# A change to a kernel

A Trainium2 kernel in Tile. Each change is traced through the code before it is run; then its result is given, and at the end why.

## The inputs

From the reference program:

~~~python
D_MODEL = 1024
BATCH = 1
SEQ = 256
DEPTH = 4
GRID_W = 64
CTX_LEN = 256
N_MIXERS = 3
N_A = (DEPTH + 2) // 3
N_B = (DEPTH + 1) // 3
N_C = DEPTH // 3
ALPHA = (2.0 * DEPTH) ** 0.25
BETA_INIT = (8.0 * DEPTH) ** -0.25
D_FF = 4 * D_MODEL
EPS = 1e-6
LN_EPS = 1e-5
H_A = 8
DK_A = D_MODEL // H_A
DV_A = D_MODEL // H_A
KEY_A = H_A * DK_A
VAL_A = H_A * DV_A
CONV_CH_A = 2 * KEY_A + VAL_A
IN_A = CONV_CH_A + VAL_A + 4 * H_A
CONV_K = 5
CHUNK_A = 64
H_B = 8
DH_B = D_MODEL // (2 * H_B)
DV_B = 2 * DH_B
QK_B = 2 * H_B * DH_B
IN_B = 2 * QK_B + H_B * DV_B
Q_BLOCK = 128
ROPE_BASE = 10000.0
H_C = 4
DQK_C = D_MODEL // (2 * H_C)
DV_C = D_MODEL // H_C
QK_C = H_C * DQK_C
VAL_C = H_C * DV_C
IN_C = 2 * QK_C + 2 * VAL_C + 4 * H_C
CHUNK_C = 64
kernel_name = 'hybrid_gdn_diffattn_mlstm_deepnorm_dit'
~~~

The reference program's inputs, by name, type and shape:

~~~text
x: float32 [1, 256, 1024]
c: float32 [1, 1024]
ctx: float32 [1, 256, 1024]
c_ctx: float32 [1024]
w_mod: float32 [4, 1024, 6144]
b_mod: float32 [4, 6144]
ln_g: float32 [4, 2, 1024]
ln_b: float32 [4, 2, 1024]
w_in_a: float32 [2, 1024, 4128]
conv_a: float32 [2, 5, 3072]
a_log_a: float32 [2, 2, 8]
dt_bias_a: float32 [2, 2, 8]
norm_a: float32 [2, 128]
w_out_a: float32 [2, 1024, 1024]
w_in_b: float32 [1, 1024, 3072]
lam_b: float32 [1, 4, 64]
subln_b: float32 [1, 128]
w_out_b: float32 [1, 1024, 1024]
w_in_c: float32 [1, 1024, 3088]
gate_bias_c: float32 [1, 4, 4]
norm_c: float32 [1, 1024]
w_out_c: float32 [1, 1024, 1024]
w1: float32 [4, 1024, 4096]
w2: float32 [4, 4096, 1024]
~~~

## The kernel

This version passes the check below. Parts that the changes do not touch are left out, as marked.

~~~python
import math
from contextlib import ExitStack
import numpy as np
import concourse.bass as bass
import concourse.tile as tile
from concourse import mybir
from concourse._compat import with_exitstack
F32 = mybir.dt.float32
F32R = mybir.dt.float32r
I32 = mybir.dt.int32
AF = mybir.ActivationFunctionType
ALU = mybir.AluOpType
AX = mybir.AxisListType
P = 128
D = 1024
NT = 512
NS = 256
DEPTH = 4
ALPHA = (2.0 * DEPTH) ** 0.25
EPS = 1e-6
LN_EPS = 1e-5
LAM_INIT = 0.8 - 0.6 * math.exp(-0.3)
NEG = -1.0e30
LO, HI = slice(0, NT), slice(NT, 2 * NT)
CTX = slice(0, NS)
LAT = slice(NS, NT)
STREAM = (CTX, LAT)
BOTH = (0, 1)
WPRI = 300
# ... lines 30 to 35 stand in the diff
for _name, _w in (("b_mod", 4 * 48), ("ln_g", 64), ("ln_b", 64), ("conv", 240), ("norm_a", 2), ("a_log", 32),
                  ("dt_bias", 32), ("subln", 1), ("lam", 256), ("gate_bias", 16), ("norm_c", 8), ("c", 16)):
    OFF[_name] = _n
    _n += _w
NPAR = _n
COFF = {}
_n = 0
for _name in ("ident", "tri_f", "tri_b", "neg_f", "neg_b", "ones"):
# ... lines 44 to 46 left out
def c128(c):
    return slice(128 * c, 128 * c + 128)
def span(streams):
    return slice(0, NT) if len(streams) == 2 else STREAM[streams[0]]
class Net:
    def __init__(self, ctx, tc, ins, out, layers, dbg):
        self.tc, self.nc, self.ins, self.out, self.dbg = tc, tc.nc, ins, out, dbg
        self.layers = layers
        mk = lambda name, bufs, **k: ctx.enter_context(tc.tile_pool(name=name, bufs=bufs, **k))
        self.const = mk("const", 1)
        self.small = mk("small", 2)
        self.wp = mk("wp", 3)
# ... lines 59 to 61 left out
    def u(self, name, cols=1024):
        return self.up.tile([P, cols], F32, tag="u", name=name)
    def ps(self, name="psd", tag="d"):
        return self.psp.tile([P, NT], F32, tag=tag, name=name, bufs={"d": 3, "s": 3, "o": 2}[tag])
    def sm(self, name, n, bufs=2):
        return self.small.tile([P, n], F32, tag=name, name=name, bufs=bufs)
    def cst(self, name):
        return self.cons[:, COFF[name]:COFF[name] + 128]
    def par(self, name, i, n=1):
        return self.pars[:, OFF[name] + i:OFF[name] + i + n]
    def wblock(self, src, keep=False):
        nc = self.nc
        with self.tc.high_priority(offset=WPRI):
            raw = self.wp.tile([P, 1024], F32, tag="raw", name="raw", bufs=WRAW)
            nc.sync.dma_start(out=raw, in_=src)
            if keep:
                hi, lo = (self.u(n)[:, :].bitcast(F32R) for n in ("khi", "klo"))
            else:
                hi, lo = (self.wp.tile([P, 1024], F32R, tag=n, name=n, bufs=WHL)[:, :] for n in ("whi", "wlo"))
            nc.scalar.copy(hi, raw)
            nc.vector.tensor_tensor(out=lo, in0=raw, in1=hi.bitcast(F32), op=ALU.subtract)
        return hi, lo
    def dense(self, w, act, ps, streams=BOTH):
        nc = self.nc
        hi, lo = w
        c = span(streams)
        for k in range(8):
            rh, rl = act[k]
            s = c128(k)
            nc.tensor.matmul(ps[:, c], hi[:, s], rh[:, c], start=k == 0, stop=False)
            nc.tensor.matmul(ps[:, c], hi[:, s], rl[:, c], start=False, stop=False)
            nc.tensor.matmul(ps[:, c], lo[:, s], rh[:, c], start=False, stop=k == 7)
    def proj(self, src, act, streams=BOTH):
        ps = self.ps()
# ... lines 96 to 106 stand in the diff
        self.nc.vector.tensor_tensor(out=lo, in0=src, in1=hi.bitcast(F32), op=ALU.subtract)
    def new_act(self, nm, n=8):
        r = []
        for _ in range(n):
            t = self.u(nm)
            r.append((t[:, HI].bitcast(F32R), t[:, LO].bitcast(F32R)))
        return r
    def setup(self):
        nc = self.nc
        self.cons = self.const.tile([P, NCONST], F32, name="cons")
        self.pars = self.const.tile([P, NPAR], F32, name="pars")
        nc.scalar.dma_start(out=self.pars, in_=self.ins["params"])
        nc.scalar.dma_start(out=self.cons, in_=self.ins["consts"])
        c16 = self.par("c", 0, 16)
        th = self.sm("th", 16, 1)
        nc.scalar.activation(th, c16, AF.Tanh, scale=0.5)
        nc.vector.scalar_tensor_tensor(out=th, in0=th, scalar=1.0, in1=c16, op0=ALU.add, op1=ALU.mult)
        self.sil = self.const.tile([P, 8, 32], F32, name="sil")
# ... lines 125 to 130 stand in the diff
        for v in (LN_EPS, EPS):
            self.bias[v] = self.const.tile([P, 1], F32, name=f"bias{len(self.bias)}")
            nc.vector.memset(self.bias[v], v)
        def scaled(name, src, f):
            t = self.const.tile([P, src.shape[1]], F32, name=name)
            nc.vector.tensor_scalar(out=t, in0=src, scalar1=f, scalar2=None, op0=ALU.mult)
            return t
        self.lng = scaled("lng", self.par("ln_g", 0, 64), -0.5)
        self.lnag = scaled("lnag", self.par("ln_g", 0, 64), -0.5 * ALPHA)
        self.lnab = scaled("lnab", self.par("ln_b", 0, 64), ALPHA)
        self.convh = scaled("convh", self.par("conv", 0, 240), 0.5)
        self.normh = scaled("normh", self.par("norm_a", 0, 2), 0.5)
        self.normch = scaled("normch", self.par("norm_c", 0, 8), 0.5)
        self.gsub = scaled("gsub", self.par("subln", 0), 1.0 - LAM_INIT)
        self.mod = {}
        self.lag = []
    def later(self, n, f, *a):
        self.lag.append([n, f, a])
    def tick(self):
        now = [e for e in self.lag if e[0] <= 1]
        self.lag = [[n - 1, f, a] for n, f, a in self.lag if n > 1]
        for _, f, a in now:
            f(*a)
# ... lines 154 to 191 stand in the diff
            else:
                o = (li * 2 + lnk) * 8
                nc.vector.scalar_tensor_tensor(out=a[:, ss], in0=sc, scalar=1.0, in1=self.lng[:, o:o + 8], op0=ALU.add, op1=ALU.mult)
                nc.vector.scalar_tensor_tensor(out=b[:, ss], in0=sc, scalar=1.0, in1=self.par("ln_b", o, 8), op0=ALU.add, op1=ALU.mult)
                nc.vector.tensor_tensor(out=b[:, ss], in0=b[:, ss], in1=sh, op=ALU.add)
        return a, b
    def emit_h(self, m, b, s, aff, act):
        i = 8 * s + b
        c = STREAM[s]
        hi, lo = act[b]
        if b % 4 == 0:
            self.hf = self.u("hf")
        hf = self.hf[:, 256 * (b % 4):256 * (b % 4) + 256]
        self.nc.vector.tensor_scalar(out=hf, in0=m, scalar1=aff[0][:, i:i + 1], scalar2=aff[1][:, i:i + 1], op0=ALU.mult, op1=ALU.add)
        self.split(hf, hi[:, c], lo[:, c])
    def start_x(self, li):
        nc = self.nc
        xs = []
        for b in range(0, 8, 2):
# ... lines 211 to 222 stand in the diff
        c = span(streams)
        self.xa = []
        for b in range(0, 8, 2):
            t = self.u("xa")
            v = t.rearrange("p (b t) -> p b t", b=2)
            nc.gpsimd.dma_start(out=v[:, :, c], in_=(self.ins["x"] if first else self.spill)[:, b:b + 2, c])
            if first:
                nc.scalar.mul(v[:, :, c], v[:, :, c], ALPHA)
            self.xa += [t[:, LO], t[:, HI]]
    def residual(self, ps, li, j, b, s, acc=None):
        nc = self.nc
        c = STREAM[s]
        x = self.xa[b][:, c]
        nc.vector.scalar_tensor_tensor(out=x, in0=ps[:, c], scalar=self.mvec(li, s, j, b, 1), in1=x, op0=ALU.mult, op1=ALU.add)
        if acc is not None and b:
            nc.vector.tensor_tensor(out=acc, in0=self.xa[0][:, c] if b == 1 else acc, in1=x, op=ALU.add)
    def layer_norm(self, li, lnk, s, acc, aff, act, spill=None):
        nc = self.nc
        c = STREAM[s]
# ... lines 242 to 251 left out
        rt = self.u("rs", NT)
        r, t = rt[:, CTX], rt[:, LAT]
# ... lines 254 to 258 left out
        base = (li * 2 + lnk) * 8
        for b in range(8):
            x = xa[b][:, c]
            nc.vector.tensor_tensor(out=x, in0=x, in1=r, op=ALU.mult)
            if act is None:
                nc.vector.tensor_scalar(out=x, in0=x, scalar1=self.lng[:, base + b:base + b + 1], scalar2=self.par("ln_b", base + b),
                                        op0=ALU.mult, op1=ALU.add)
                nc.sync.dma_start(out=self.out[:, b], in_=x)
            else:
                self.emit_h(x, b, s, aff, act)
# ... lines 269 to 272 left out
    def out_norm(self, srcs, operand, li, gate, lnk, streams, aff, act, spill=None):
        kept = {}
        for s in streams:
            acc = self.u("acc", NS)
            for b in range(8):
                if b in kept:
                    w = kept[b]
                else:
                    w = self.wblock(srcs[b], keep=len(streams) == 2 and b < KEEP)
                    if len(streams) == 2 and b < KEEP:
                        kept[b] = w
                ps = self.ps()
                self.dense(w, operand, ps, (s,))
                self.residual(ps, li, gate, b, s, acc)
            self.layer_norm(li, lnk, s, acc, aff, act, spill)
    def rsqrt_small(self, x, n, name):
        nc = self.nc
        y, t, h = (self.sm(name + k, n) for k in "yth")
# ... lines 291 to 293 left out
        for _ in range(3):
# ... lines 295 to 297 left out
        return y
    def mlp(self, li, act, streams, aff, nact, spill):
        nc = self.nc
        cs = span(streams)
        for qt in range(4):
# ... lines 303 to 309 stand in the diff
                r = self.u("relu", NT)[:, cs]
                nc.scalar.activation(r, ps[:, cs], AF.Relu)
                nc.scalar.activation(r, r, AF.Square)
                self.split(r, hi[:, cs], lo[:, cs])
            if qt == 3:
                self.out_norm([self.ins["w2"][li, qt, b] for b in range(8)], u, li, 5, 1, streams, aff(), nact, spill)
                break
            for b in range(8):
                ps = self.proj(self.ins["w2"][li, qt, b], u, streams)
                for s in streams:
                    self.residual(ps, li, 5, b, s)
    def run(self):
        self.setup()
        L = self.layers
        act = self.start_x(L[0])
        for n, li in enumerate(L):
            last = n == len(L) - 1
# ... lines 327 to 335 stand in the diff
            w = self.ins[("w_out_a", "w_out_b", "w_out_c")[kind]]
# ... lines 337 to 352 stand in the diff
        nc = self.nc
        e, z, q = (self.sm(name + k, n, 1) for k in "ezq")
        nc.scalar.activation(e, x, AF.Abs)
        nc.scalar.activation(e, e, AF.Exp, scale=-1.0)
        nc.vector.tensor_scalar(out=z, in0=e, scalar1=2.0, scalar2=None, op0=ALU.add)
# ... lines 358 to 367 left out
    def gdn_gates(self, j, ps, G):
        nc = self.nc
        rows = self.u("grow", NT)
        nc.scalar.copy(rows[0:32, :], ps[0:32, :])
        tp = self.ps("gtp", "s")
        for c in range(4):
            nc.tensor.transpose(tp[:, 32 * c:32 * c + 32], rows[0:32, c128(c)], self.cst("ident")[0:32, 0:32])
        src = tp[:, 0:128].rearrange("p (c d w g h) -> p c w d g h", c=4, d=2, w=2, g=2)
        dgh = lambda t, c: t[:, 16 * c:16 * c + 16].rearrange("p (g d h) -> p d g h", g=2, d=2)
        nat = lambda n: self.par(n, 16 * j, 16).rearrange("p (d g h) -> p d g h", d=2, g=2)
        a, beta, g = self.sm("ga", 64, 1), self.sm("beta", 64, 1), self.sm("gg", 64, 1)
        yield
        for c in range(4):
            nc.vector.tensor_tensor(out=dgh(a, c), in0=src[:, c, 0], in1=nat("dt_bias"), op=ALU.add)
            nc.scalar.activation(dgh(beta, c), src[:, c, 1], AF.Tanh, scale=0.5)
        nc.vector.tensor_scalar(out=beta, in0=beta, scalar1=0.5, scalar2=0.5, op0=ALU.mult, op1=ALU.add)
        sp = self.softplus(a, 64, "gs")
        ea = self.sm("gea", 16, 1)
        nc.scalar.activation(dgh(ea, 0), nat("a_log"), AF.Exp)
        for c in range(4):
            cs = slice(16 * c, 16 * c + 16)
# ... lines 389 to 392 left out
        for d, tri in enumerate(("tri_f", "tri_b")):
            nc.tensor.matmul(dv(cp[:, 0:64], d), self.cst(tri), dv(g, d), start=True, stop=True)
        nc.tensor.matmul(cp[:, 64:128], self.cst("ones"), g, start=True, stop=True)
        gc, egl, edl, neg = (self.sm(n, 64, 1) for n in ("gc", "egl", "edl", "neg"))
# ... lines 397 to 404 left out
        nc.tensor.transpose(tp2[0:64, 0:128], gc, self.cst("ident"))
# ... lines 406 to 410 left out
    def conv_silu(self, j, blk, ps, out, streams):
        nc = self.nc
        cs, n = span(streams), len(streams)
# ... lines 414 to 419 left out
        for t in (0, 1, 3, 4):
            d = t - 2
            o = slice(max(0, -d), NS - max(0, d))
            i = slice(max(0, d), NS - max(0, -d))
# ... lines 424 to 429 left out
    def norms(self, src, chunks, dst, i, mul, add):
        nc = self.nc
        a, b = 128 * chunks[0], 128 * chunks[-1] + 128
        sq = self.u("nsq", NT)
        nc.scalar.activation(sq[:, a:b], src[:, a:b], AF.Square)
        ps = self.ps("nps", "s")
        for c in chunks:
            nc.tensor.matmul(ps[:, c:c + 1], sq[:, c128(c)], self.cst("ones")[:, 0:1], start=True, stop=True)
        nc.vector.tensor_scalar(out=dst.rearrange("p (c h) -> p c h", c=4)[:, chunks[0]:chunks[-1] + 1, i],
                                in0=ps[:, chunks[0]:chunks[-1] + 1], scalar1=mul, scalar2=add, op0=ALU.mult, op1=ALU.add)
    def gdn_inverse(self, bn):
# ... lines 441 to 444 left out
        sl = lambda n, s=32: slice(s * n, s * n + s)
        for d, b, q, lo in quad:
            for hf in range(2):
                nc.scalar.copy(cv[sl(q), 16 * lo + 8 * hf:16 * lo + 8 * hf + 8, :], bn[d][hf][sl(b), :, sl(b)])
# ... lines 449 to 458 left out
        for j in range(31):
            r, c = 31 - j, j + 1
            t3 = tmp[:, 0:r * c].rearrange("p (i c) -> p i c", i=r)
            nc.vector.tensor_tensor(out=t3, in0=G3[:, j + 1:32, j:j + 1].to_broadcast([P, r, c]),
                                    in1=W3[:, j:j + 1, 0:c].to_broadcast([P, r, c]), op=ALU.mult)
# ... lines 464 to 473 left out
        for d, b, q, lo in quad:
            pq, pb = sl(q), sl(b)
            for hf in range(2):
                nc.scalar.copy(bn[d][hf][pb, :, pb], R[d][pq, 16 * lo + 8 * hf:16 * lo + 8 * hf + 8, :])
            if b // 2 == d:
                nc.scalar.copy(T64[pb, :, 32 * (b % 2):32 * (b % 2) + 32], R[1 - d][pq, sl(lo, 16), :])
            elif b == 2 - d:
                nc.scalar.copy(T32[pb], R[1 - d][pq, sl(lo, 16), :])
# ... lines 482 to 487 left out
        qs = self.u("qs", NT)
# ... lines 489 to 502 left out
        for d, r, c in pairs:
            for hf in range(2):
                nc.scalar.copy(bn[d][hf][sl(r), :, sl(c)], x1v[sl(r), 8 * hf:8 * hf + 8])
# ... lines 506 to 508 left out
        H = (slice(0, 64), slice(64, 128))
        for hf in range(2):
            q2 = self.ps("q2", "s")
            q2v = b3(q2, 8)
            q2s = self.u("q2s", NT)
            q2sv = b3(q2s, 8)
            for i in range(8):
                for d in range(2):
                    nc.tensor.matmul(q2v[H[1 - d], i, :], bn[d][hf][H[d], i, H[1 - d]], T64[H[d], 8 * hf + i, :], start=True, stop=True)
# ... lines 518 to 526 left out
    def gdn_prep(self, g, G, st):
        nc = self.nc
        ss = st["ss"]
# ... lines 530 to 541 left out
    def gdn_chain(self, g, G, st, chunks):
# ... lines 543 to 549 left out
        for c in range(4):
            hf, m0 = c // 2, 4 * (c % 2)
# ... lines 552 to 560 left out
            for d in range(2):
                for h in range(4):
                    hh = c128(4 * d + h)
                    nc.vector.scalar_tensor_tensor(out=e[:, hh], in0=e[:, hh], scalar=col("gc", c, d, h),
                                                   in1=self.cst(("neg_f", "neg_b")[d]), op0=ALU.subtract, op1=ALU.min)
            nc.scalar.activation(e, e, AF.Exp)
            for d in range(2):
                if m0 == 0:
                    bn[d][hf] = t8("bn")
                    if c in chunks:
                        qkm[d][hf] = t8("qkm")
                for h in range(4):
                    i = (2 * c + d) * 4 + h
                    nc.vector.scalar_tensor_tensor(out=bn[d][hf][:, m0 + h, :], in0=kk[:, c128(h)], scalar=nb[:, i:i + 1],
                                                   in1=e[:, c128(4 * d + h)], op0=ALU.mult, op1=ALU.mult)
                if c in chunks:
                    nc.vector.tensor_tensor(out=qkm[d][hf][:, m0:m0 + 4, :], in0=qk.rearrange("p (h x) -> p h x", h=4),
# ... lines 578 to 580 left out
    def gc_row(self, G, c, g, d=None, out=None):
        r0, n = (8 * (2 * c + g), 8) if d is None else (8 * (2 * c + g) + 4 * d, 4)
        e = self.u("row") if out is None else out
        self.nc.gpsimd.dma_start(out=e.rearrange("p (x t) -> p x t", x=n),
                                 in_=G["drow"][r0:r0 + n, :].unsqueeze(0).to_broadcast([P, n, 128]))
# ... lines 586 to 600 left out
    def gdn_scan(self, g, j, G, st, chunks):
# ... lines 602 to 604 left out
        ms = self.sm("oms", 16)
        S, ops, seen, ob = [None, None], {}, {}, {}
        for s in range(4):
# ... lines 608 to 611 left out
            if s == 0:
                X = [[vR(h, cc[d]) for h in range(4)] for d in range(2)]
            else:
                kp = []
                for d in range(2):
# ... lines 617 to 619 left out
                    kp.append(p)
                xt = self.u("X")
                X = [[xt[:, c128(4 * d + h)] for h in range(4)] for d in range(2)]
                for d in range(2):
                    for h in range(4):
                        nc.vector.scalar_tensor_tensor(out=X[d][h], in0=kp[d][:, c128(h)], scalar=col("neg", cc[d], d, h),
                                                       in1=vR(h, cc[d]), op0=ALU.mult, op1=ALU.add)
            ys = []
            for d in range(2):
                c = cc[d]
                yp = self.ps("yp", "s")
                for h in range(4):
                    nc.tensor.matmul(yp[:, c128(h)], bn[d][c // 2][:, 4 * (c % 2) + h, :], X[d][h], start=True, stop=True)
# ... lines 633 to 641 left out
                ys.append(y)
# ... lines 643 to 682 left out
    def gdn_norm(self, sx, st, ms, o):
        nc = self.nc
        q8 = slice(8 * sx, 8 * sx + 8)
# ... lines 686 to 691 left out
    def gdn_gate(self, sx, j, st):
        nc = self.nc
        o = st["on"][sx]
        for h in range(4):
            if h % 2 == 0:
                tp = self.ps("otp", "s")
            for ci in range(2):
                nc.tensor.transpose(tp[:, c128(2 * (h % 2) + ci)], o[:, c128(4 * ci + h)], self.cst("ident"))
            z = st["z"][h][:, STREAM[sx]]
# ... lines 701 to 704 left out
            hi, lo = st["o"][h]
            self.split(z, hi[:, STREAM[sx]], lo[:, STREAM[sx]])
        yield
    def gdn(self, j, li, act, need):
        nc = self.nc
        streams = BOTH if need else (1,)
# ... lines 711 to 723 stand in the diff
            self.later(2, self.norms, t[:, LO], (0, 1, 2, 3), st["ss"], i, 1.0, EPS)
            if i == 3:
# ... lines 726 to 732 stand in the diff
        def v_job(g, i):
            st = sts[g]
            t = self.u("kv")
            st["kv"].append(t)
            ps = self.proj(src[j, 16 + 4 * g + i], act)
            v = self.conv_silu(j, 16 + 4 * g + i, ps, None, BOTH)
            self.later(2, natural, t, st, i, v)
        def natural(t, st, i, v):
            for half, m in ((0, st["kq"][i]), (1, v)):
                tp = self.ps("ktp", "s")
                for c in range(4):
                    nc.tensor.transpose(tp[:, c128(c)], m[:, c128(c)], self.cst("ident"))
# ... lines 745 to 749 left out
        def z_job(g, i):
            if i % 2 == 0:
                self.zt = self.u("z")
            t = self.zt[:, HI if i % 2 else LO]
            sts[g]["z"].append(t)
            ps = self.proj(src[j, 24 + 4 * g + i], act, streams)
            z = t[:, cs]
# ... lines 757 to 763 stand in the diff
        ns = len(streams)
        for i in range(3):
            k_job(0, i)
        self.weave([(k_job, 0, 3)] + jobs(q_job, 0), [gates], 1)
# ... lines 768 to 774 stand in the diff
        def step():
            while live:
                try:
                    next(live[0])
                    return
                except StopIteration:
                    live.pop(0)
        for w, (f, g, i) in enumerate(jobs):
            f(g, i)
            self.tick()
            for _ in range(n if w >= wait else 0):
                step()
        self.flush()
        while live:
            step()
    def v_block(self, src, act):
        nc = self.nc
        ws = [self.wblock(src[kp], keep=True) for kp in range(4)]
        for t in range(4):
            ps = self.ps()
            for k in range(8):
                hi, lo = ws[k // 2]
                w = slice(512 * (k % 2), 512 * (k % 2) + 512)
                nc.tensor.matmul(ps, act[k][0][:, c128(t)], hi[:, w], start=k == 0, stop=False)
                nc.tensor.matmul(ps, act[k][1][:, c128(t)], hi[:, w], start=False, stop=False)
                nc.tensor.matmul(ps, act[k][0][:, c128(t)], lo[:, w], start=False, stop=k == 7)
            yield t, ps
    def rope_evac(self, ps, out, rope, scale):
# ... lines 803 to 805 left out
        nc.vector.stream_shuffle(sw, ps[:, LAT], [(k + 16) % 32 for k in range(32)])
        nc.vector.scalar_tensor_tensor(out=out[:, LAT], in0=ps[:, LAT], scalar=scale, in1=rope[:, 0:NS], op0=ALU.mult, op1=ALU.mult)
        nc.vector.scalar_tensor_tensor(out=sw, in0=sw, scalar=scale, in1=rope[:, NS:2 * NS], op0=ALU.mult, op1=ALU.mult)
        nc.vector.tensor_tensor(out=out[:, LAT], in0=out[:, LAT], in1=sw, op=ALU.add)
    def att_scores(self, qk, nlam):
# ... lines 811 to 814 left out
        for qt in range(4):
            n = 256 if qt < 2 else 512
            e = ce[:, 512 * qt:512 * qt + 512] if qt < 2 else self.u("el")
            mx, z = self.sm("mx", 2, 4), self.sm("z2", 2, 4)
            for t in range(2):
                sp = self.ps("sp", "s")[:, 0:n]
                h = slice(64 * t, 64 * t + 64)
                nc.tensor.matmul(sp, q[h, c128(qt)], k[h, 0:n], start=True, stop=True)
                nc.vector.tensor_reduce(out=mx[:, t:t + 1], in_=sp, op=ALU.max, axis=AX.X, negate=True)
# ... lines 824 to 828 left out
            res.append(e[:, 0:n])
            yield res
    def att_values(self, h, res, v, o, ms):
        nc = self.nc
        aT = []
        for s in range(2):
            t = self.u("aT").rearrange("p (k q) -> p k q", q=NS)
            for q2 in range(2):
# ... lines 837 to 839 left out
                for kt in range(nk):
                    nc.tensor.transpose(tp[:, c128(kt)], e[:, c128(kt)], self.cst("ident"))
                nc.scalar.copy(t[:, 0:nk, c128(q2)], tp[:, 0:128 * nk].rearrange("p (k q) -> p k q", q=128))
                yield
            aT.append(t)
# ... lines 845 to 854 left out
    def att_finish(self, os, ms, res):
# ... lines 856 to 859 left out
        for i in range(4):
# ... lines 861 to 864 left out
            for qt in range(4):
                nc.tensor.transpose(tp[:, c128(qt)], os[i][:, c128(qt)], self.cst("ident"))
            t = self.u("ao")
            hi, lo = t[:, HI].bitcast(F32R), t[:, LO].bitcast(F32R)
            nc.scalar.mul(hi, tp, self.gsub)
            nc.vector.scalar_tensor_tensor(out=lo, in0=tp, scalar=self.gsub, in1=hi.bitcast(F32), op0=ALU.mult, op1=ALU.subtract)
            res.append((hi, lo))
            yield
    def attention(self, j, li, act, need):
        nc = self.nc
        rope = self.u("rope", NT)
        nc.gpsimd.dma_start(out=rope, in_=self.ins["rope"])
        lam = self.par("lam", 0, 256)
        lt, ls, nlam = self.sm("lamt", 64, 1), self.sm("lams", 2, 1), self.sm("nlam", 1, 1)
        for i in range(2):
            nc.vector.scalar_tensor_tensor(out=lt, in0=lam[:, 128 * i:128 * i + 64], scalar=1.0, in1=lam[:, 128 * i + 64:128 * i + 128],
                                           op0=ALU.mult, op1=ALU.mult, accum_out=ls[:, i:i + 1])
        nc.scalar.activation(ls, ls, AF.Exp)
# ... lines 883 to 893 stand in the diff
        def v_job(g):
            for t, ps in self.v_block(self.ins["w_v_b"][g], act):
                nc.scalar.copy(vals[t][:, 512 * g:512 * g + 512], ps)
                yield
        def s_job(h):
            for sc[h] in self.att_scores(qk.pop(h), nlam):
                yield
        def t_job(h):
            if h % 4 == 0:
                om[h // 4] = [], self.sm("ams", 16)
            os, ms = om[h // 4]
            if h % 2 == 0:
                self.onat = self.u("onat")
# ... lines 907 to 913 stand in the diff
        run(s_job(0))
# ... lines 915 to 924 stand in the diff
            next(s, None)
            next(t, None)
# ... lines 927 to 934 stand in the diff
            next(fin, None)
            if h == 3:
                fin = self.att_finish(*om[0], out)
        run(fin)
        run(self.att_finish(*om[1], out))
        return out
    def mlstm_gates(self, ps, G):
        nc = self.nc
        ident = self.cst("ident")
        rows = self.u("mrow", NT)
        nc.scalar.copy(rows[0:32, :], ps[0:32, :])
        tp = self.ps("mtp", "s")
        for t in range(4):
            nc.tensor.transpose(tp[:, 32 * t:32 * t + 32], rows[0:32, c128(t)], ident[0:32, 0:32])
        src = tp[:, 0:128].rearrange("p (t r) -> p t r", t=4)
        gn = self.sm("mgn", 64, 1)
        nc.vector.tensor_tensor(out=gn.rearrange("p (t r) -> p t r", t=4), in0=src[:, :, 0:16],
                                in1=self.par("gate_bias", 0, 16).unsqueeze(1).to_broadcast([P, 4, 16]), op=ALU.add)
        gv = gn.rearrange("p (t d w h) -> p t d w h", t=4, d=2, w=2)
        v3 = lambda x: x.rearrange("p (d t h) -> p d t h", d=2, t=4)
        nf, lsum, bc, R = (self.sm(n, 32, 1) for n in ("mnf", "mls", "mbc", "mR"))
# ... lines 956 to 962 left out
        for d, tri in enumerate(("tri_f", "tri_b")):
            nc.tensor.matmul(cp[:, 16 * d:16 * d + 16], self.cst(tri), lf[:, 16 * d:16 * d + 16], start=True, stop=True)
        nc.tensor.matmul(cp[:, 32:64], self.cst("ones"), lf, start=True, stop=True)
# ... lines 966 to 977 left out
        for d in range(2):
            for t in range(4):
                nc.tensor.matmul(rp[32 * d:32 * d + 4, c128(t)], v3(R)[:, d, t], ident, start=True, stop=True)
        Mt = self.u("mM")
        M, rb = Mt[:, LO], Mt[:, HI]
        for q in (slice(0, 4), slice(32, 36)):
# ... lines 984 to 986 left out
        scan(slice(0, 4), slice(0, NT), 0.0)
        scan(slice(32, 36), slice(255, None, -1), 0.0)
        scan(slice(32, 36), slice(511, 255, -1), M[32:36, 0:1])
        yield
        drow = self.dram.tile([4, 2, 512], F32, tag="mdr", name="mdr")
        em = self.sm("mem", 32, 1)
        nM = self.u("mnM", NT)
        for d in range(2):
            q = slice(32 * d, 32 * d + 4)
# ... lines 996 to 998 left out
            for t in range(4):
                nc.tensor.transpose(mp[:, 4 * t:4 * t + 4], M[q, c128(t)], ident[q, 32 * d:32 * d + 4])
# ... lines 1001 to 1003 left out
    def mlstm_weights(self, h, q, k, G):
# ... lines 1005 to 1007 left out
        nc.gpsimd.dma_start(out=nm.rearrange("p (d t) -> p d t", d=2), in_=G["drow"][h:h + 1].to_broadcast([P, 2, 512]))
# ... lines 1009 to 1012 left out
        for jt in range(4):
# ... lines 1014 to 1017 left out
            elif jt == 2:
                for i in range(2):
                    nc.tensor.matmul(kq[:, STREAM[i]], k[:, c128(2 + i)], q[:, LAT], start=True, stop=True)
            o = 0 if jt < 2 else 256 * (jt - 2) - 256
            wt = self.u("mw")
            W.append(wt)
            for d in range(2):
# ... lines 1025 to 1028 left out
                nc.vector.scalar_tensor_tensor(out=w[:, dg], in0=m[:, dg], scalar=rj, in1=self.cst(("neg_f", "neg_b")[d]),
# ... lines 1030 to 1036 left out
    def mlstm_values(self, h, W, va, G, hs, ms):
# ... lines 1038 to 1040 left out
        for it in range(4):
            for d in range(2):
# ... lines 1043 to 1047 left out
                den = self.sm("den", 1, 4)
# ... lines 1049 to 1059 left out
    def mlstm_finish(self, h, hs, ms, th, out):
# ... lines 1061 to 1067 left out
        for vb in range(2):
            tp = self.ps("htp", "s")
            for it in range(4):
                nc.tensor.transpose(tp[:, c128(it)], hv[:, it, c128(vb)], self.cst("ident"))
            x = th[:, HI if vb else LO]
            out += self.new_act("mo", 1)
            hi, lo = out[-1]
            g = self.normch[:, 2 * h + vb:2 * h + vb + 1]
            nc.vector.scalar_tensor_tensor(out=x, in0=x, scalar=1.0, in1=tp, op0=ALU.add, op1=ALU.mult)
            nc.scalar.mul(hi, x, g)
            nc.vector.scalar_tensor_tensor(out=lo, in0=x, scalar=g, in1=hi.bitcast(F32), op0=ALU.mult, op1=ALU.subtract)
            yield
    def mlstm(self, j, li, act, need):
# ... lines 1081 to 1093 stand in the diff
            else:
                nc.scalar.copy(qk[h][:, HI], ps)
        def o_job(h, vb):
            ps = self.proj(src[8 + 2 * h + vb], act)
            if vb == 0:
                th[h] = self.u("mth")
            nc.scalar.activation(th[h][:, HI if vb else LO], ps, AF.Tanh, scale=0.5)
        def w_job(h):
            for W[h] in self.mlstm_weights(h, qk[h][:, LO], qk[h][:, HI], G):
                yield
        def t_job(h):
            hs, ms = self.u("hs"), self.sm("mms", 4)
# ... lines 1106 to 1112 stand in the diff
            for t, ps in self.v_block(self.ins["w_v_c"][g], act):
# ... lines 1114 to 1120 stand in the diff
            o_job(h, 0)
            next(w, None)
            o_job(h, 1)
            next(w, None)
# ... lines 1125 to 1140 stand in the diff
@with_exitstack
def kernel_body(ctx: ExitStack, tc: tile.TileContext, ins, out, layers=(0, 1, 2, 3), dbg=None, cls=Net):
    cls(ctx, tc, ins, out, layers, dbg).run()
def _cols(a):
    return np.ascontiguousarray(a.reshape(-1, P).T)
def _rep(a):
    return np.broadcast_to(a.reshape(1, -1), (P, a.size))
def _blocks(w):
    k, m = w.shape
    a = w.reshape(k // 1024, 8, P, m // P, P)
    return np.ascontiguousarray(a.transpose(3, 0, 2, 1, 4)).reshape(m // P, k // 1024, P, 1024)
def _moving(w):
    k, m = w.shape
    a = w.reshape(4, 2, P, m // 512, 512)
    return np.ascontiguousarray(a.transpose(3, 0, 2, 1, 4)).reshape(m // 512, 4, P, 1024)
def _consts():
    c = np.zeros((P, NCONST), np.float32)
    i = np.arange(P)
    put = lambda n, a: c.__setitem__((slice(None), slice(COFF[n], COFF[n] + a.shape[1])), a)
    put("ident", np.eye(P, dtype=np.float32))
    put("tri_f", (i[:, None] <= i[None, :]).astype(np.float32))
    put("tri_b", (i[:, None] >= i[None, :]).astype(np.float32))
    put("neg_f", np.where(i[:, None] <= i[None, :], 0.0, NEG).astype(np.float32))
    put("neg_b", np.where(i[:, None] >= i[None, :], 0.0, NEG).astype(np.float32))
    put("ones", np.ones((P, P), np.float32))
    t = np.arange(NS)
    pos = np.stack([t // 64, t % 64]).astype(np.float32)
    half = 32
    inv = (np.float32(10000.0) ** (-np.arange(0, half, 2, dtype=np.float32) / np.float32(half))).astype(np.float32)
    d = i % 64
    ang = pos[d // 32] * inv[d % 16][:, None]
    sign = np.where((d % 32) < 16, -1.0, 1.0).astype(np.float32)[:, None]
    return c, np.concatenate([np.cos(ang).astype(np.float32), np.sin(ang).astype(np.float32) * sign], 1)
def prepare(x, c, ctx, c_ctx, w_mod, b_mod, ln_g, ln_b, w_in_a, conv_a, a_log_a, dt_bias_a, norm_a, w_out_a,
            w_in_b, lam_b, subln_b, w_out_b, w_in_c, gate_bias_c, norm_c, w_out_c, w1, w2):
# ... lines 1176 to 1182 stand in the diff
    put("ln_g", _cols(ln_g))
    put("ln_b", _cols(ln_b))
    put("conv", np.ascontiguousarray(conv_a.reshape(2, 5, 24, P).transpose(3, 0, 2, 1)).reshape(P, 240))
    put("norm_a", _cols(norm_a))
    put("a_log", _rep(a_log_a))
# ... lines 1188 to 1192 left out
    put("c", np.ascontiguousarray(np.stack([c_ctx, c[0]]).reshape(2, 8, P).transpose(2, 1, 0)).reshape(P, 16))
    f["params"] = p
    f["consts"], f["rope"] = _consts()
    ga = np.zeros((2, 1024, P), np.float32)
    ga[:, :, :32] = w_in_a[:, :, 4096:4128]
    f["w_in_a"] = np.stack([_blocks(np.concatenate([w_in_a[j, :, :4096], ga[j]], 1))[:, 0] for j in range(2)])
    f["w_qk_b"] = _blocks(w_in_b[0, :, :2048])[:, 0]
    f["w_v_b"] = _moving(w_in_b[0, :, 2048:])
    gc = np.zeros((1024, P), np.float32)
    gc[:, :16] = w_in_c[0, :, 3072:3088]
    f["w_qkog_c"] = _blocks(np.concatenate([w_in_c[0, :, :1024], w_in_c[0, :, 2048:3072], gc], 1))[:, 0]
    f["w_v_c"] = _moving(w_in_c[0, :, 1024:2048])
    f["w_out_a"] = np.stack([_blocks(w_out_a[j])[:, 0] for j in range(2)])
    f["w_out_b"] = _blocks(w_out_b[0])[None, :, 0]
    f["w_out_c"] = _blocks(w_out_c[0])[None, :, 0]
    f["w1"] = np.stack([_blocks(w1[i])[:, 0] for i in range(DEPTH)])
    f["w2"] = np.stack([_blocks(w2[i]).transpose(1, 0, 2, 3) for i in range(DEPTH)])
    return f
def kernel(**inputs):
    import concourse.bacc as _bacc
    from concourse.bass_utils import run_bass_kernel_spmd as _run
    arrays = prepare(**{k: np.asarray(v) for k, v in inputs.items()})
    nc = _bacc.Bacc("TRN2", target_bir_lowering=False, num_devices=1)
    ins, feed = {}, {}
    for name, a in arrays.items():
        a = np.ascontiguousarray(a)
        feed[f"in_{name}_dram"] = a
        ins[name] = nc.dram_tensor(f"in_{name}_dram", a.shape, mybir.dt.from_np(a.dtype), kind="ExternalInput").ap()
    out = nc.dram_tensor("out_0_dram", (P, 8, NS), F32, kind="ExternalOutput").ap()
    with tile.TileContext(nc) as tc:
        kernel_body(tc, ins, out)
    r = _run(nc, [feed], core_ids=[0])
    y = r.results[0]["out_0_dram"]
    return np.ascontiguousarray(y.transpose(1, 0, 2).reshape(D, NS).T).reshape(1, NS, D)
~~~

## The check

Each version is built for the chip and then run in the instruction-level simulator with its race detector on. The run must end, and the outputs must be finite and agree with the reference within bounds. A version can fail by a data race, a semaphore race, a deadlock, NaN or inf, wrong values, a read of memory that it has not written, or a refusal by the build. The simulator fills memory that was never written with NaN and refuses most reads of bytes that still belong to an earlier tile. Tile gives a tile its slot at its first write; tiles of one tag take their slots in the order in which the code first writes them, while other ready work may be reordered; a deadlock over slots is found when the kernel is built. The race detector takes semaphore waits and drains, with what follows from them, as order. Queue order serves between TensorE's matmuls and transposes, except in the row-tile case below; on another engine it does not order a compute instruction's write after an earlier compute instruction's read, whatever the distance. It also counts as data races, when nothing orders them, two engines on one PSUM bank and 32-partition quadrant, reads included; two matmuls from different row tiles of one tiling mode into one bank and quadrant; and two Pool instructions in which different Q7 cores both read or both write the same 16 partitions, the cores being counted from each operand's start partition. A wait on an engine's compute instruction covers its earlier compute instructions. Most reads of SBUF or PSUM bytes last written under another tensor's name are refused, padding included.

## Change 1, to the kernel above

~~~diff
--- before.py
+++ after.py
@@ -30,6 +30,7 @@
 NU = 37
 WRAW, WHL, WM = 3, 2, 3
 KEEP = 6
+NFIRST = 6
 ORDER = ((0, 1, 2, 3), (1, 0, 3, 2))
 OFF = {}
 _n = 0
@@ -96,11 +97,18 @@
         self.dense(self.wblock(src), act, ps, streams)
         return ps
     def proj_first(self, srcs, act):
+        nc = self.nc
         ws = [self.wblock(s, keep=True) for s in srcs]
-        pss = [self.ps(tag="d" if i < 3 else "o") for i in range(len(srcs))]
-        for s in BOTH:
-            for w, ps in zip(ws, pss):
-                self.dense(w, act, ps, (s,))
+        pss = [self.ps(tag="dddoos"[i]) for i in range(len(srcs))]
+        for w, ps in zip(ws, pss):
+            self.dense(w, act, ps, (0,))
+        for k in range(8):
+            rh, rl = act[k]
+            s = c128(k)
+            for (hi, lo), ps in zip(ws, pss):
+                nc.tensor.matmul(ps[:, LAT], hi[:, s], rh[:, LAT], start=k == 0, stop=False)
+                nc.tensor.matmul(ps[:, LAT], hi[:, s], rl[:, LAT], start=False, stop=False)
+                nc.tensor.matmul(ps[:, LAT], lo[:, s], rh[:, LAT], start=False, stop=k == 7)
         return pss
     def split(self, src, hi, lo):
         self.nc.scalar.copy(hi, src)
@@ -125,6 +133,8 @@
         nc.vector.memset(self.sil, 0.0)
         nc.vector.tensor_scalar(out=self.sil[:, :, 0:2], in0=th.rearrange("p (k s) -> p k s", s=2), scalar1=0.5,
                                 scalar2=None, op0=ALU.mult)
+        self.sel = self.const.tile([P, 2], F32, name="sel")
+        nc.vector.tensor_reduce(out=self.sel, in_=self.cst("ident").rearrange("p (g x) -> p x g", g=4)[:, 0:2], op=ALU.add, axis=AX.X)
         self.onesd = self.const.tile([P, 128], F32, name="onesd")
         nc.vector.memset(self.onesd, 1.0 / D)
         self.bias = {}
@@ -154,38 +164,38 @@
     def flush(self):
         while self.lag:
             self.tick()
-    def emit_mod(self, li, jp):
+    def mod_chunk(self, li, v, hf):
         nc = self.nc
         if li not in self.mod:
             self.mod[li] = self.sm("mod", 96)
-        m = self.mod[li].rearrange("p (s j) -> p s j", s=2)
         ps = self.ps("modps", "s")
-        for k in range(8):
-            for hf in range(2):
-                w = self.wp.tile([P, 1024], F32, tag="wm", name="wm", bufs=WM)
-                nc.sync.dma_start(out=w, in_=self.ins["w_mod"][li, jp, k, hf])
-                for g in (2 * hf, 2 * hf + 1):
-                    nc.tensor.matmul(ps[32 * g:32 * g + 32, :], self.sil[:, k, :], w[:, 512 * (g % 2):512 * (g % 2) + 512],
-                                     start=k == 0, stop=k == 7, tile_position=(0, 32 * g))
-        sb = self.u("modsb", 512)
+        ws = []
+        for g in range(4):
+            w = self.wp.tile([P, 1024], F32, tag="wm", name="wm", bufs=WM)
+            nc.sync.dma_start(out=w, in_=self.ins["w_mod"][li, v, hf, g])
+            ws.append(w)
+        for i in range(2):
+            for g in range(4):
+                nc.tensor.matmul(ps[32 * g:32 * g + 32, :], self.sil[:, 2 * g + i, :], ws[g][:, 512 * i:512 * i + 512],
+                                 start=i == 0, stop=i == 1, tile_position=(0, 32 * g))
+        sb = self.u("modsb", NT)
         nc.scalar.copy(sb, ps)
         pt = self.ps("modpt", "s")
         for t in range(4):
-            nc.tensor.transpose(pt[:, c128(t)], sb[:, c128(t)], self.cst("ident"))
-        src = pt.rearrange("p (t g s) -> p t g s", t=4, g=4)
-        for s in range(2):
-            dst = m[:, s, 16 * jp:16 * jp + 16].rearrange("p (g t) -> p t g", g=4)
-            bm = self.par("b_mod", li * 48 + 16 * jp, 16).rearrange("p (g t) -> p t g", g=4)
-            nc.vector.tensor_tensor(out=dst, in0=src[:, :, :, s], in1=bm, op=ALU.add)
+            nc.tensor.matmul(pt[:, 2 * t:2 * t + 2], sb[:, c128(t)], self.sel, start=True, stop=True)
+        o = 8 * v + 4 * hf
+        nc.vector.tensor_tensor(out=self.mod[li].rearrange("p (s j) -> p s j", s=2)[:, :, o:o + 4],
+                                in0=pt[:, 0:8].rearrange("p (t s) -> p s t", s=2),
+                                in1=self.par("b_mod", li * 48 + o, 4).unsqueeze(1).to_broadcast([P, 2, 4]), op=ALU.add)
     def mvec(self, li, s, j, b=0, n=8):
         o = 48 * s + 8 * j + b
         return self.mod[li][:, o:o + n]
-    def affine(self, li, lnk, nli, j):
-        nc = self.nc
-        a, b = self.sm("affA", 16), self.sm("affB", 16)
+    def affine(self, li, lnk, nli, j, ab=None, b0=0, n=8):
+        nc = self.nc
+        a, b = ab or (self.sm("affA", 16), self.sm("affB", 16))
         for s in BOTH:
-            ss = slice(8 * s, 8 * s + 8)
-            sh, sc = self.mvec(nli, s, j), self.mvec(nli, s, j + 1)
+            ss = slice(8 * s + b0, 8 * s + b0 + n)
+            sh, sc = self.mvec(nli, s, j, b0, n), self.mvec(nli, s, j + 1, b0, n)
             if lnk is None:
                 nc.vector.tensor_scalar(out=a[:, ss], in0=sc, scalar1=1.0, scalar2=None, op0=ALU.add)
                 nc.vector.tensor_copy(b[:, ss], sh)
@@ -211,12 +221,15 @@
             x = self.u("x0")
             nc.scalar.dma_start(out=x.rearrange("p (b t) -> p b t", b=2), in_=self.ins["x"][:, b:b + 2])
             xs += [x[:, LO], x[:, HI]]
-        self.emit_mod(li, 0)
-        aff = self.affine(li, None, li, 0)
         act = self.new_act("h")
-        for s in BOTH:
-            for b in range(8):
-                self.emit_h(xs[b][:, STREAM[s]], b, s, aff, act)
+        aff = self.sm("affA", 16), self.sm("affB", 16)
+        for hf in range(2):
+            for v in (0, 1):
+                self.mod_chunk(li, v, hf)
+            self.affine(li, None, li, 0, aff, 4 * hf, 4)
+            for s in BOTH:
+                for b in range(4 * hf, 4 * hf + 4):
+                    self.emit_h(xs[b][:, STREAM[s]], b, s, aff, act)
         return act
     def load_res(self, first, streams):
         nc = self.nc
@@ -303,7 +316,7 @@
             u = self.new_act("u")
             first = []
             if qt == 0 and len(streams) == 2:
-                first = self.proj_first([self.ins["w1"][li, f] for f in range(4)], act)
+                first = self.proj_first([self.ins["w1"][li, f] for f in range(NFIRST)], act)
             for f in range(8):
                 ps = first[f] if f < len(first) else self.proj(self.ins["w1"][li, qt * 8 + f], act, streams)
                 hi, lo = u[f]
@@ -327,9 +340,12 @@
             need = not last
             kind, j = li % 3, li // 3
             streams = BOTH if need else (1,)
-            self.todo = [(li, 1), (li, 2)]
+            if n == 0:
+                self.todo = [(li, v, hf) for v in range(2, 6) for hf in range(2)]
+            if need:
+                self.todo += [(L[n + 1], v, hf) for v in range(6) for hf in range(2)]
             o = self.mix(kind, j, li, act, need)
-            self.fill(2)
+            self.fill(20)
             self.load_res(n == 0, streams)
             aff = self.affine(li, 0, li, 3)
             act = self.new_act("h")
@@ -337,16 +353,15 @@
             self.out_norm([w[j, b] for b in range(8)], o, li, 2, 0, streams, aff, act)
             nact, spill = None, None
             if not last:
-                self.emit_mod(L[n + 1], 0)
                 nact = self.new_act("h")
                 spill = self.dram.tile([P, 8, NT], F32, tag="spill", name="spill")
             self.mlp(li, act, streams, lambda: None if last else self.affine(li, 1, L[n + 1], 0), nact, spill)
             self.spill = spill
             act = nact
     def fill(self, n=1):
-        for _ in range(n):
-            if self.todo:
-                self.emit_mod(*self.todo.pop(0))
+        for c in self.todo[:n]:
+            self.mod_chunk(*c)
+        self.todo = self.todo[n:]
     def mix(self, kind, j, li, act, need):
         return getattr(self, ("gdn", "attention", "mlstm")[kind])(j, li, act, need)
     def softplus(self, x, n, name):
@@ -711,13 +726,15 @@
         chunks = (0, 1, 2, 3) if need else (2, 3)
         cs = span(streams)
         src = self.ins["w_in_a"]
-        first = self.proj_first([src[j, b] for b in (8, 9, 10, 32)], act)
+        first = self.proj_first([src[j, b] for b in (8, 9, 10, 32, 11, 0)[:NFIRST]], act)
         G = {}
         sts = [dict(kq=[], kv=[], z=[], o=[], on={}, ss=self.sm("ss", 16), qe=self.sm("qe", 16)) for _ in range(2)]
         gates = self.gdn_gates(j, first[3], G)
+        pre = dict(zip(((8, 0), (8, 1), (8, 2), None, (8, 3), (0, 0)), first))
         def k_job(g, i):
             st = sts[g]
-            ps = first[i] if g == 0 and i < 3 else self.proj(src[j, 8 + 4 * g + i], act)
+            ps = pre.pop((8, i), None) if g == 0 else None
+            ps = ps or self.proj(src[j, 8 + 4 * g + i], act)
             t = self.u("kq")
             st["kq"].append(t)
             self.conv_silu(j, 8 + 4 * g + i, ps, t[:, LO], BOTH)
@@ -726,7 +743,8 @@
                 self.later(6, self.gdn_prep, g, G, st)
         def q_job(g, i):
             st = sts[g]
-            ps = self.proj(src[j, 4 * g + i], act, streams)
+            ps = pre.pop((0, i), None) if g == 0 else None
+            ps = ps or self.proj(src[j, 4 * g + i], act, streams)
             t = st["kq"][i]
             self.conv_silu(j, 4 * g + i, ps, t[:, HI], streams)
             self.later(2, self.norms, t[:, HI], chunks, st["qe"], i, EPS * 128.0, EPS * EPS * 128.0)
@@ -757,7 +775,7 @@
             nc.scalar.activation(z, ps[:, cs], AF.Tanh, scale=0.5)
             nc.vector.scalar_tensor_tensor(out=z, in0=z, scalar=1.0, in1=ps[:, cs], op0=ALU.add, op1=ALU.mult)
         jobs = lambda f, g: [(f, g, i) for i in range(4)]
-        mods = [(lambda *_: self.fill(1), 0, 0)]
+        mods = [(lambda *_: self.fill(2), 0, 0)]
         ch = [self.gdn_chain(g, G, sts[g], chunks) for g in range(2)]
         sc = [self.gdn_scan(g, j, G, sts[g], chunks) for g in range(2)]
         gt = [self.gdn_gate(s, j, sts[g]) for g in range(2) for s in streams]
@@ -768,7 +786,7 @@
         self.weave(jobs(v_job, 0) + jobs(k_job, 1) + jobs(q_job, 1), [ch[0]], 2, 2)
         self.weave([], [sc[0]], 1)
         self.weave(jobs(v_job, 1) + jobs(z_job, 0) + jobs(z_job, 1), [ch[1]], 2, 0)
-        self.weave(mods * 2, [sc[1]] + gt, 8)
+        self.weave(mods * 10, [sc[1]] + gt, 1)
         return sts[0]["o"] + sts[1]["o"]
     def weave(self, jobs, gens, n, wait=0):
         live = list(gens)
@@ -883,11 +901,11 @@
         nc.vector.tensor_tensor(out=nlam, in0=ls[:, 1:2], in1=ls[:, 0:1], op=ALU.subtract)
         nc.vector.tensor_scalar(out=nlam, in0=nlam, scalar1=-LAM_INIT, scalar2=None, op0=ALU.add)
         src = self.ins["w_qk_b"]
-        first = self.proj_first([src[b] for b in (0, 8, 1, 9)], act)
+        first = self.proj_first([src[b] for b in (0, 8, 1, 9, 2, 10)[:NFIRST]], act)
         qk, v, sc, om, out = {}, {}, {}, {}, []
         vals = [self.u("v") for _ in range(4)]
         def p_job(h, i):
-            ps = first[2 * h + i] if h < 2 else self.proj(src[8 * i + h], act)
+            ps = first[2 * h + i] if 2 * h + i < NFIRST else self.proj(src[8 * i + h], act)
             if i == 0:
                 qk[h] = self.u("qk")
             self.rope_evac(ps, qk[h][:, HI if i else LO], rope, 1.0 if i else 64.0 ** -0.5)
@@ -907,7 +925,8 @@
             os.append(self.onat[:, 512 * (h % 2):512 * (h % 2) + 512])
             yield from self.att_values(h, sc.pop(h), vals, os[-1], ms)
         run = lambda *g: [None for x in g for _ in x]
-        for h in range(2):
+        ahead = NFIRST // 2
+        for h in range(ahead):
             for i in range(2):
                 p_job(h, i)
         run(v_job(0))
@@ -915,10 +934,10 @@
         fin = iter(())
         vg = v_job(1)
         for h in range(8):
-            if h + 2 < 8:
-                p_job(h + 2, 0)
+            if h + ahead < 8:
+                p_job(h + ahead, 0)
             else:
-                self.fill(1)
+                self.fill(2)
             s = s_job(h + 1) if h < 7 else iter(())
             t = t_job(h)
             next(s, None)
@@ -927,8 +946,10 @@
             next(t, None)
             if h < 4:
                 next(vg, None)
-            if h + 2 < 8:
-                p_job(h + 2, 1)
+            if h + ahead < 8:
+                p_job(h + ahead, 1)
+            else:
+                self.fill(2)
             run(s)
             run(t)
             next(fin, None)
@@ -1081,13 +1102,14 @@
         nc = self.nc
         src = self.ins["w_qkog_c"]
         G, qk, W, th, out = {}, {}, {}, {}, []
-        first = self.proj_first([src[b] for b in (0, 4, 1, 16)], act)
+        first = self.proj_first([src[b] for b in (0, 4, 1, 16, 5, 2)[:NFIRST]], act)
         gates = self.mlstm_gates(first[3], G)
+        pre = dict(zip(((0, 0), (0, 1), (1, 0), None, (1, 1), (2, 0)), first))
         va = [self.u("va", 1028).rearrange("p (h v) -> p h v", h=4) for _ in range(4)]
         for t in range(4):
             nc.gpsimd.memset(va[t][:, :, 256:257], 1.0)
         def p_job(h, i):
-            ps = first[2 * h + i] if 2 * h + i < 3 else self.proj(src[4 * i + h], act)
+            ps = pre.pop((h, i), None) or self.proj(src[4 * i + h], act)
             if i == 0:
                 qk[h] = self.u("qk")
                 nc.scalar.mul(qk[h][:, LO], ps, 128.0 ** -0.5)
@@ -1106,7 +1128,7 @@
             yield from self.mlstm_values(h, W.pop(h), va, G, hs, ms)
             yield from self.mlstm_finish(h, hs, ms, th.pop(h), out)
         run = lambda *g: [None for x in g for _ in x]
-        for h, i in ((0, 0), (0, 1), (1, 0)):
+        for h, i in ((0, 0), (0, 1), (1, 0), (1, 1), (2, 0)):
             p_job(h, i)
         next(gates)
         for g in range(2):
@@ -1114,7 +1136,6 @@
                 nc.scalar.copy(va[t][:, 2 * g:2 * g + 2, 0:256], ps.rearrange("p (h v) -> p h v", h=2))
                 next(gates, None)
         run(gates)
-        p_job(1, 1)
         run(w_job(0))
         for h in range(4):
             w = w_job(h + 1) if h < 3 else iter(())
@@ -1125,16 +1146,18 @@
             t = t_job(h)
             next(t)
             next(t)
-            if h + 2 < 4:
+            if 1 < h + 2 < 4 and h:
                 p_job(h + 2, 0)
-            else:
-                self.fill(1)
+            elif h:
+                self.fill(2)
             next(w, None)
             next(t)
             next(t)
             next(w, None)
             if h + 2 < 4:
                 p_job(h + 2, 1)
+            else:
+                self.fill(2)
             run(w)
             run(t)
         return out
@@ -1176,7 +1199,7 @@
     f = {}
     tok = np.concatenate([ctx[0], x[0]], 0)
     f["x"] = np.ascontiguousarray(tok.T.reshape(8, P, NT).transpose(1, 0, 2))
-    f["w_mod"] = np.ascontiguousarray(w_mod.reshape(DEPTH, 8, P, 3, 2, 1024).transpose(0, 3, 1, 4, 2, 5))
+    f["w_mod"] = np.ascontiguousarray(w_mod.reshape(DEPTH, 4, 2, P, 6, 2, 512).transpose(0, 4, 5, 1, 3, 2, 6)).reshape(DEPTH, 6, 2, 4, P, 1024)
     p = np.zeros((P, NPAR), np.float32)
     put = lambda n, a: p.__setitem__((slice(None), slice(OFF[n], OFF[n] + a.shape[1])), a)
     put("b_mod", _cols(b_mod))
~~~

### Trace

1. The hunks in order.
- Constants: `NFIRST = 6`. `WRAW, WHL, WM = 3, 2, 3` stands unchanged.
- `proj_first`: PSUM tags `"dddoos"`, and the LAT half runs k outermost.
- `setup`: new `sel` [P, 2], a reduce of `ident`.
- `emit_mod` becomes `mod_chunk`: four `wm` tiles per chunk, one PSUM bank `modps`, `modsb`, one bank `modpt`, eight columns of `mod`.
- `affine` gains `ab, b0, n`; `start_x` goes by halves.
- `mlp` calls `proj_first` with six sources.
- `run`, `fill`: `todo` now holds (li, v, hf).
- `gdn`, `attention`, `mlstm`: six first products, the `pre` dictionaries, new fill places.
- `prepare`: new layout of `w_mod`.

2. `proj_first` banks. Six calls take three `d`, two `o` and one `s`. `ps` has bufs d 3, s 3, o 2, which sums to 8 banks, so none is oversubscribed. In the CTX half, k=0 starts and k=7 stops per bank. In the LAT half each bank gets its own `start=k == 0`, which clears the bits of the bank but not the CTX data, and the CTX group is already complete. Six interleaved groups sit in six different banks. Closed.

3. Six kept weights take 12 `u` tiles, and `act` takes 8. That is 20 of NU = 37 at a mixer's start. This place closes; `x0` adds four at most.

4. `sel`. `ident` viewed "p (g x) -> p x g" with g=4 has x=32. `[:, 0:2]` is [P, 2, 4], reduced along X to [P, 2], so sel[p, s] is 1 where p % 32 == s. `cons` is loaded by the DMA before it, and Tile tracks that read. Closed.

5. Weight layout. `reshape(DEPTH, 4, 2, P, 6, 2, 512)` has axes (li, g, i, p, v, hf, x). The transpose (0,4,5,1,3,2,6) gives (li, v, hf, g, p, i, x), reshaped to [.., 4, P, 1024]. Tile g holds input block 2g+i at columns 512i. The matmul takes `self.sil[:, 2 * g + i, :]` with `ws[g][:, 512 * i:...]`. These agree. ps row 32g+s holds the sum over two k blocks, and the `sel` matmul sums over g. All 128 rows of `ps` are written, because `sil` was memset and has 32 columns.

6. Destination. Column v*1024 + hf*512 + 128t + m is block 8v+4hf+t, and `o = 8 * v + 4 * hf`. in0 is [P, 2, 4] by "(t s) -> p s t", the bias broadcast is [P, 2, 4], and the destination is [P, 2, 4]. Values are right.

7. Slots of `wm`. The first chunk is (li, 0, 0), hf=0:
~~~
w = self.wp.tile([P, 1024], F32, tag="wm", name="wm", bufs=WM)
nc.sync.dma_start(out=w, in_=self.ins["w_mod"][li, v, hf, g])
ws.append(w)
~~~
g=0 takes slot 0, g=1 slot 1, g=2 slot 2. g=3 needs a fourth slot and WM is 3. It must wait for the release of ws[0], which comes after the last reader of ws[0]. The readers come in the order
(i=0: g0, g1, g2, g3), (i=1: g0, g1, g2, g3).
The last reader of ws[0] is (i=1, g0). It is written after (i=0, g3), which reads ws[3]. Is this a cycle?

8. The cycle needs an order from (i=0, g3) to (i=1, g0). Both write the one tile `ps`, one PSUM bank, in quadrants 3 and 0. By bytes they are disjoint, so a purely byte-wise tracker could let (i=1, g0) go ahead, because other ready work may be reordered. However, Tile tracks PSUM dependencies by bank within a tensor, and a pair of TensorE instructions in one bank is held in queue order. Queue order kept between the two means (i=1, g0) is placed after (i=0, g3). Then: the DMA of ws[3] waits for the release of ws[0]; that release waits for (i=1, g0); that is placed behind (i=0, g3); and that waits for the DMA of ws[3]. The cycle is closed with no outside help.

9. Was the old loop exposed to this? The old code wrote one `wm` tile, used it in two matmuls at once, and never read it again. One slot would have served it, so WM = 3 was only prefetch there. The change makes four tiles live at once against the same three.

10. `high_priority` touches only `wblock`, and no other user of `wm` frees a slot. The first call comes from `start_x`, so the stop is at the first modulation chunk.

11. `start_x` halves. With hf=0, chunks v=0 and v=1 write blocks 0..3 of shift and scale for both streams. `affine(..., 4*hf, 4)` reads exactly these and writes columns 0..3 and 8..11. `emit_h` for b 0..3 reads i = 8s+b, all written. Closed.

12. `todo`. Layer 0: 8 chunks plus 12 for the next layer, filled by `mods * 10` with two each, or by `fill(20)`. Layer 1: 12 chunks, attention fills at h = 5, 6, 7 twice, two each, which is 12. Layer 2: fills at h = 2, 3 give 8, and `fill(20)` takes the rest. The last layer adds none, and its mod is complete. Tag `mod` has two buffers; mod[2] is written in layer 1, after the last read of mod[0] in layer 0's mlp. Closed.

13. First products in the mixers. gdn: the keys are (8,0), (8,1), (8,2), gates, (8,3), (0,0), matching blocks 8, 9, 10, 32, 11, 0. `first[5]` holds one `s` bank until `q_job(0, 0)`, leaving two for gates and norms, each short-lived. mlstm: blocks 0, 4, 1, 16, 5, 2 match (0,0), (0,1), (1,0), gates, (1,1), (2,0). (2,1) comes at h=0, and (3,0), (3,1) at h=1. Attention: heads 0, 1, 2 come first, head h+3 in the loop. One more `qk` tile is live than before. The lines that allocate the rest of `u` there are left out in part, so the total cannot be formed.

14. Column tiles of `modps`. All four share row tile 0 with tile_position (0, 32g), in different quadrants, so neither a row-tile conflict nor a bit clear across groups arises.

15. Weighing. Arithmetic, layout, banks and fill counts all close. The one fault is four live `wm` tiles on three slots, with matmuls on one bank in an order that needs the fourth before the first is released. The only escape is a scheduler that lifts (i=1, g0), (i=1, g1) or (i=1, g2) over (i=0, g3), which bank-wise queue order does not grant. The forecast is a slot deadlock found when the kernel is built, at the first `mod_chunk`.

Verdict before the run: it deadlocks (chance of passing: 27 in 100).

### Result

The version deadlocked.

~~~text
DeadlockException: Deadlock detected!
Tile raw_301 (needed by I-302, InstDMACopy from kernel.py::77) is waiting for a slot of tag 'raw' (without tag= or offset=, a tile's tag is its name) of pool 'wp' (bufs=3); all of that tag's slots are held by raw_283, raw_289, raw_295.
Tile wm_130 (needed by I-131, InstDMACopy from kernel.py::175) is waiting for a slot of tag 'wm' (without tag= or offset=, a tile's tag is its name) of pool 'wp' (bufs=3); all of that tag's slots are held by wm_124, wm_126, wm_128.
Tile gea_19562 (needed by I-19563, InstActivation from kernel.py::401) is waiting for a slot of tag 'gea' (without tag= or offset=, a tile's tag is its name) of pool 'small' (bufs=1); all of that tag's slots are held by gea_732.
If the tiles on a line above must be live at the same time, raise bufs= for their tag or give some of them another tag.
  line 1245, in kernel: with tile.TileContext(nc) as tc:
~~~

## Trying a fix

Steps 7 and 8 found it: wm_130 is the first chunk's fourth tile, and wm_124, wm_126 and wm_128 hold all three slots. Each tile must finish both matmuls before a later tile is needed; swapping the loops supplies that without the space of a fourth slot.

~~~diff
--- before.py
+++ after.py
@@ -175,6 +175,6 @@
             nc.sync.dma_start(out=w, in_=self.ins["w_mod"][li, v, hf, g])
             ws.append(w)
-        for i in range(2):
-            for g in range(4):
+        for g in range(4):
+            for i in range(2):
                 nc.tensor.matmul(ps[32 * g:32 * g + 32, :], self.sil[:, 2 * g + i, :], ws[g][:, 512 * i:512 * i + 512],
                                  start=i == 0, stop=i == 1, tile_position=(0, 32 * g))
~~~

With g outermost, both readers of ws[0] need neither ws[3] nor a matmul behind it, so its slot comes free. Each quadrant keeps its own start and stop pair, so the sums stand, and no space is added. The risk is a hidden slot shortage: the additional live `qk` tile in attention, or modulation chunks between the steps of the gdn scan, whose lines are partly left out. The local cure is firm, so a pass is more likely than not. Chance of passing: 77 in 100.

The patched version passed the check.

The run confirms that swapping the loops cures the deadlock at three slots; it was not run on a chip. "Each tile must finish both matmuls before a later tile is needed" is too strict: three tiles may be live, and only the fourth needs the first one's slot. The patch still cannot load all four tiles before one is released, since three slots never allow that. Raising `WM` to 4 would allow it, at 4 KiB a partition; the printed lines do not show whether that space is free.

## Why change 1 failed

The deciding rule is slots per tag against tiles live together: a tile keeps its slot until its last reader, and the four tiles of a chunk share the `WM` slots of `wm`. It comes from the code and the message. The link from the first tile's last reader to the fourth tile's first is likely the queue order kept between TensorE writes to the one `ps` bank; the message does not print that edge. The older loop used each tile in two matmuls at once, then dropped it.

On a chip. The build stops while the instructions are being ordered, so no program exists and nothing reaches a chip.

The trace in hindsight. Steps 7 and 8 decided it. Step 8's order between quadrants of one bank rested on queue order between TensorE instructions. The result agrees with it without printing it, and the patched version, which changes nothing but the loop order, passes. Step 12 holds: the first `todo` has 8 + 12 = 20 chunks, and `mods * 10` with two each takes all 20, so `fill(20)` finds none left in layer 0. Its attention count, 3 × 2 × 2 = 12, holds too. Step 13 left the `u` total open; the patched version leaves `NU` alone and passes, which settles it, since a slot deadlock would have been found when the kernel was built.

To carry over. When a loop is changed to gather several tiles of one tag before their readers run, find how many of them must be live together, and compare that number with the tag's `bufs`. That the writes stand ahead of the readers in the code does not by itself decide it: the patched loop still writes the four loads first, but the last reader of `ws[0]` no longer stands behind a matmul that reads `ws[3]`.
